# A change to a kernel

A Trainium2 kernel in raw Bass. Each change is traced through the code before it is run; then its result is given, and at the end why.

## The inputs

From the reference program:

~~~python
D_MODEL = 1024
BATCH = 1
SEQ = 512
DEPTH = 2
GRID_W = 64
CTX_LEN = 256
N_EVEN = (DEPTH + 1) // 2
N_ODD = DEPTH // 2
NORM_EPS = 1e-6
N_MOD = 6
SSD_WIDTH = D_MODEL
SSD_HEAD_DIM = 64
SSD_HEADS = SSD_WIDTH // SSD_HEAD_DIM
SSD_STATE = 128
SSD_GROUPS = 2
SSD_CONV = 3
SSD_CHUNK = 128
SSD_XBC = SSD_WIDTH + 2 * SSD_GROUPS * SSD_STATE
DT_PROJ_SCALE = 0.1
HY_WIDTH = D_MODEL
HY_SHORT = 3
HY_BANDS = 16
HY_EMB = 1 + 2 * HY_BANDS
HY_FFN = 64
HY_FAST_DECAY = 0.3
HY_SLOW_DECAY = 1.5
HY_DECAY_TARGET = 1e-2
COL_XBC = SSD_WIDTH
COL_DT = COL_XBC + SSD_XBC
COL_HY = COL_DT + 2 * SSD_HEADS
IN_COLS = COL_HY + 3 * HY_WIDTH
MIX_WIDTH = SSD_WIDTH + HY_WIDTH
ATTN_HEAD_DIM = 64
ATTN_Q_HEADS = 16
ATTN_KV_HEADS = 4
ATTN_GROUP = ATTN_Q_HEADS // ATTN_KV_HEADS
ATTN_Q_WIDTH = ATTN_Q_HEADS * ATTN_HEAD_DIM
ATTN_KV_WIDTH = ATTN_KV_HEADS * ATTN_HEAD_DIM
QKV_COLS = ATTN_Q_WIDTH + 2 * ATTN_KV_WIDTH
ATTN_SCALE = ATTN_HEAD_DIM ** -0.5
WINDOW = 128
ATTN_BLOCK = 128
~~~

The reference program's inputs, by name, type and shape:

~~~text
x: float32 [1, 512, 1024]
c: float32 [1, 1024]
ctx: float32 [1, 256, 1024]
c_ctx: float32 [1024]
ada_w: float32 [2, 1024, 6144]
ada_b: float32 [2, 6144]
norm1_g: float32 [2, 1024]
norm2_g: float32 [2, 1024]
hy_in_w: float32 [1, 1024, 5664]
ssd_conv_w: float32 [1, 3, 1536]
ssd_conv_b: float32 [1, 1536]
ssd_dt_bias: float32 [1, 2, 16]
ssd_a_log: float32 [1, 2, 16]
ssd_d: float32 [1, 16]
ssd_norm_g: float32 [1, 1024]
hy_conv_w: float32 [1, 3, 3072]
hy_conv_b: float32 [1, 3072]
hy_w1: float32 [1, 33, 64]
hy_b1: float32 [1, 64]
hy_w2: float32 [1, 64, 64]
hy_b2: float32 [1, 64]
hy_w3: float32 [1, 64, 64]
hy_b3: float32 [1, 64]
hy_w4: float32 [1, 64, 2048]
hy_freq: float32 [1, 3, 64]
hy_bias: float32 [1, 1024]
hy_out_w: float32 [1, 2048, 1024]
attn_qkv_w: float32 [1, 1024, 1536]
attn_sinks: float32 [1, 16]
attn_out_w: float32 [1, 1024, 1024]
ffn_w_in: float32 [2, 1024, 5632]
ffn_w_out: float32 [2, 2816, 1024]
final_g: float32 [1024]
~~~

## The kernel

This version passes the check below. Parts that the changes do not touch are left out, as marked.

~~~python
import concourse.bass as bass
import numpy as np
from concourse import mybir
from contextlib import ExitStack
D = 1024
LAT, CTX = 512, 256
TOK = LAT + CTX
P = 128
KT = D // P
HEADS, HD, GROUPS, STATE = 16, 64, 2, 128
XBC_BLKS = (D + 2 * GROUPS * STATE) // P
HY_FFN, HY_BANDS = 64, 16
# ... lines 13 to 23 left out
STEPS = 2 * TOK // P
# ... lines 25 to 28 left out
SEGS = ((0, LAT), (LAT, TOK))
# ... lines 30 to 38 left out
def weight_jobs():
    jobs, at = [], {}
    def stage(name, items):
        at[name] = len(jobs)
        jobs.extend(items)
    ada0 = [("ada", 0, n) for n in range(24)]
    ada1 = [("ada", 1, n) for n in range(24)]
    stage("ada_a", ada0[:8] + ada1[:8])
    stage("uv", [j for n in range(8) for j in (("uv", 0, n), ada0[8 + 2 * n], ada0[9 + 2 * n])])
    stage("x0", [j for n in range(4) for j in (("x0", 0, n), ada1[8 + 2 * n], ada1[9 + 2 * n])])
    stage("z", [j for n in range(4) for j in (("z", 0, n), ada1[16 + 2 * n], ada1[17 + 2 * n])])
    stage("xbc", [("xbc", 0, n) for n in range(6)])
# ... lines 51 to 57 stand in the diff
            stage(f"down{layer}{half}", [("down", layer, (half, n)) for n in range(8)])
    return jobs, at
JOBS, AT = weight_jobs()
def job_blocks(kind):
    return {"ada": 0, "out0": 1, "down": 1, "v": 0}.get(kind, 2)
def plan():
    used, turn, out, last = [0, 0, 1], 0, [], None
    for kind, layer, _ in JOBS:
# ... lines 66 to 69 left out
        for u in range(n):
            pair = u if n == 2 else turn
            pairs.append((pair, used[pair]))
            used[pair] += 1
# ... lines 74 to 112 left out
def build_kernel(nc, A, out):
# ... lines 114 to 119 left out
    with ctx:
        def sb(name, shape):
            return ctx.enter_context(nc.sbuf_tensor(name, shape, f32))
        def sem(name):
            return ctx.enter_context(nc.semaphore(name))
        x_at = -(-nc.sbuf_base // 32) * 32
        Xt = sb("residual", [P, KT * TOK])
        X = Xt[:, :].rearrange("p (k t) -> p k t", k=KT)
        hn_at = -(-nc.sbuf_base // 32) * 32
        HNt = sb("normed", [P, KT * TOK])
# ... lines 130 to 138 left out
        Tt = sb("temps", [P, 4 * TOK])
# ... lines 140 to 150 left out
        HNH0 = part("normed_first_hi", x_at, 0, KT, TOK)
        YGH = part("mixed_hi", r_at, 0, 2, KT, TOK)
        YGL = [part("ssd_lo", r_at, 18432, KT, TOK), part("hyena_lo", r_at, 12288, KT, TOK)]
        HNH = part("normed_hi", r_at, 16896, KT, TOK)
        HNL = part("normed_lo", hn_at, 0, KT, TOK)
        HIDH = part("hidden_hi", r_at, 0, FH, TOK)
        HIDL = part("hidden_lo", r_at, FH * TOK, FH, TOK)
# ... lines 158 to 163 left out
        OTH = part("attended_hi", hn_at, 0, KT, LAT)
        OTL = part("attended_lo", r_at, 16896, KT, LAT)
        HN = HNt[:, :].rearrange("p (k t) -> p k t", k=KT)
        T = Tt[:, :].rearrange("p (k t) -> p k t", k=4)
# ... lines 168 to 187 left out
        KS = region(0, 2, 6, D)
        UT = region(12288, 6, KT, P)
        G = region(12288, KT, TOK)
# ... lines 191 to 194 left out
        HF = inside(Xt, 0, 3, TOK)
# ... lines 196 to 204 left out
        ZT = inside(Xt, 2560, TOK)
        Z = region(0, KT, TOK)
        XBC = region(18432, XBC_BLKS, TOK)
        XT_ = region(6144, 6, KT, P)
        BT = region(27648, 6, 2, P)
        QT = region(0, KT, LAT)
        KD = region(4096, KV, TOK)
        VT = region(7168, 6, 256)
        RC = region(8704, 2, LAT)
# ... lines 214 to 234 left out
        PS = ctx.enter_context(nc.psum_tensor("psum", [P, 8, 512], f32))
        PSF = PS[:, :, :].rearrange("p b c -> p (b c)")
        def pair(u):
            return PSF[:, 1024 * u:1024 * u + TOK]
        TP = PSF[:, 2048:2048 + TOK]
        NP = PSF[:, 3072:3072 + TOK]
        NS = PS[:, 7, 256:268]
        RS = [T[:, 2, 0:12], T[:, 2, 16:28]]
        MODP = PS[:, 7, 0:192].rearrange("p (l b c) -> p l b c", l=2, b=48)
# ... lines 244 to 250 left out
        blocks_done = sem("blocks_done")
        pair_free = [sem(f"pair_free{u}") for u in range(3)]
# ... lines 253 to 257 left out
        names = """filter_bias filter_mm filter_arg filter_reduced filter_sin
            kg_mm kg_free kg_sd kg_sq kg_ssq kg_root kg_order kd_mm kd_ev bias_in
            sq_ready sq_mm norm_sqrt norm_mul hn_ready conv_first
# ... lines 261 to 264 left out
            q_rot q_done k_done v_done
            at_nsink at_s at_max at_sink at_exp at_pt at_even at_odd at_pv at_rec at_rb at_rbs at_o
            fin_ready out_done eps_ready win2_in bias2_in mask_in
            n_rec n_spread kg_rec kg_spread inv_ready sq_order dta_split wdt_in wdt_hi wdt_lo row_copied flipped sums_ready norm_summed hn_hi hid_hi hid_ready ssq_added mixed_hi mixed_lo at_othi at_otlo"""
        (fb_ready, mlp_mm, mlp_arg, mlp_red, mlp_sin,
         kg_mm, kg_free, kg_sd, kg_sq, kg_ssq, kg_root, kg_ord, kd_mm, kd_ev, bias_in,
         sq_ready, sq_mm, n_sqrt, n_mul, hn_ready, cv_act,
# ... lines 272 to 275 left out
         q_rot, q_done, k_done, v_done,
         at_nsink, at_s, at_max, at_sink, at_exp, at_pt, at_even, at_odd, at_pv, at_rec, at_rb, at_rbs, at_o,
         fin_ready, out_done, eps_ready, win2_in, bias2_in, mask_in,
         n_rec, n_spread, kg_rec, kg_spread, inv_ready, sq_order, dta_split, wdt_in, wdt_hi, wdt_lo, row_copied, flipped, sums_ready, n_summed, hn_hi, hid_hi, hid_ready, ssq_added, mix_hi, mix_lo, at_othi, at_otlo) = (sem(n) for n in names.split())
        def at_row(ap, k):
            return ap[:, bass.ds(k, 1), :].rearrange("p a b -> p (a b)")
        def read(gs, i, b, eng):
            eng.wait_ge(pair_free[PLAN[gs[0]][b][0]], along([PLAN[g][b][1] + 1 for g in gs], i))
        def loops(eng, n, body, chain=None, per=0):
            if n == 0:
                return
            if n == 1:
                body(0)
                return
            if chain is None:
                with eng.Fori(0, n) as i:
                    body(i)
                return
            with eng.Fori(0, n) as i:
# ... lines 295 to 300 stand in the diff
            lo, hi = max(b - 1, 0), min(b + 2, 4)
            return item, g, b, j, e, lo, hi - lo
        def job_turns(eng, name, count, body, chain=None, per=0, peel=0):
            first = AT[name]
            for r in range(peel):
                body([first + r], 0, r)
            full = (count - peel) // SLOTS
# ... lines 308 to 320 left out
        def _(sp):
            def load(gs, i, old):
                s = gs[0] % SLOTS
                for b in range(2):
                    if old == "steps":
                        sp.wait_ge(s_y, 4 * STEPS)
                    if old in ("product", "steps"):
                        sp.wait_ge(blocks_done, along([2 * (g - SLOTS) + 1 + b for g in gs], i))
# ... lines 329 to 332 left out
            def run(first, end, old):
                full = (end - first) // SLOTS
                def turn(i):
                    for r in range(SLOTS):
                        load([first + n * SLOTS + r for n in range(full)], i, old)
                loops(sp, full, turn)
                for g in range(first + full * SLOTS, end):
                    load([g], 0, old)
# ... lines 341 to 345 left out
            for lo, hi in zip(cuts, cuts[1:]):
                run(lo, hi, "" if lo < SLOTS else "steps" if lo == G0 + 1 else "product")
            for half in range(2):
                ks = slice(half * KT // 2, (half + 1) * KT // 2)
                sp.wait_ge(fin_ready, (half + 1) * KT // 2)
                sp.dma_start(out[:, ks, :], HN[:, ks, 0:LAT]).then_inc(out_done, 16)
            sp.wait_ge(out_done, 32)
        @block.tensor
        def _(pe):
# ... lines 355 to 360 left out
            def pair_ready(gs, i, b):
                u = PLAN[gs[0]][b][0]
                if PLAN[gs[0]][b][1] or len(gs) > 1:
                    pe.wait_ge(pair_free[u], along([PLAN[g][b][1] for g in gs], i))
                return u
            def tiles(gs, acc, b, n, rhs, segs, first, last, by_tile=None):
                s = gs[0] % SLOTS
                for k in range(n):
                    if by_tile:
                        by_tile[0](k)
# ... lines 371 to 375 left out
                    if by_tile:
                        by_tile[1](k)
                    for lo, hi in segs:
                        ins = mm(acc[:, lo:hi], WH[:, b, k, :], low[:, lo:hi], start=False, stop=en)
                ins.then_inc(blocks_done, 1)
            def two_blocks(gs, i, rhs, segs=SEGS, between=None, by_tile=None):
                for b in range(2):
                    half_ready(gs, i, b)
                    u = pair_ready(gs, i, b)
                    tiles(gs, pair(u), b, KT, rhs, segs, True, True, by_tile if b == 0 else None)
                    if b == 0 and between:
                        between()
            def one_block(gs, i, rhs, segs=SEGS, by_tile=None):
                u = pair_ready(gs, i, 0)
                n0 = width(gs[0], 0)
                for b in range(2):
                    half_ready(gs, i, b)
                    tiles(gs, pair(u), b, width(gs[0], b), lambda k: rhs(n0 * b + k), segs, b == 0, b == 1,
                          by_tile and [lambda k, wait=wait: wait(n0 * b + k) for wait in by_tile])
            def ada(gs, i):
                for part in range(2):
                    jobs = [g + part for g in gs]
                    s = jobs[0] % SLOTS
                    for b in range(2):
# ... lines 400 to 402 left out
                        for k in range(2):
                            ins = mm(PS[0:2, 6, :], CS[:, 4 * part + 2 * b + k, :],
                                     W[:, s, 8 * b + 4 * k:8 * b + 4 * k + 4, :].rearrange("p a c -> p (a c)"),
                                     start=part == b == k == 0, stop=part == b == k == 1)
                        ins.then_inc(blocks_done, 1)
            def flips(gs, i):
# ... lines 409 to 412 left out
                for q in range(4):
                    col = along([4 * JOBS[g][2] + 2 * q + 96 * JOBS[g][1] for g in gs], i)
                    dst = PS[:, 7, bass.ds(col, 2)] if not isinstance(col, int) else PS[:, 7, col:col + 2]
                    ins = mm(dst, row[0:2, q * P:q * P + P], C[0:2, IDENT, 0:2], start=True, stop=True)
                ins.then_inc(flipped, 1)
            def waits(high, high_base, low, low_base):
                return [lambda k: pe.wait_ge(high, high_base + k + 1), lambda k: pe.wait_ge(low, low_base + k + 1)]
            hn = lambda k: (HNH0[:, k, :], HNL[:, k, :])
            def norm_sums(segs=SEGS):
                for k in range(KT):
                    pe.wait_ge(sq_ready, k + 1)
                    for a, b in segs:
                        ins = mm(NP[:, a:b], C[:, ONES, :], T[:, k % 2, a:b], start=k == 0, stop=k == KT - 1)
                    ins.then_inc(sq_mm, 1)
            def norm_sum(n, segs=SEGS):
                tiles = segs[-1][1] // P
                pe.wait_ge(sums_ready, n + 1)
                for t in range(tiles):
                    ins = mm(NS[:, 2 * t:2 * t + 2], T[:, 3, t * P:t * P + P], C[:, ONES, 0:2],
# ... lines 432 to 449 left out
            for layer in range(3):
                if layer:
                    pe.wait_ge(mlp_sin, layer)
                for a, b in SEGS:
                    if layer == 0:
                        ins = mm(PSF[0:64, a:b], W1S[0:HY_EMB, :], ZT[0:HY_EMB, a:b], start=True, stop=True)
                    else:
                        ins = mm(PSF[0:64, a:b], WS[0:64, layer - 1, :], HF[0:64, layer - 1, a:b],
# ... lines 458 to 462 left out
            for c in range(2):
                for t in range(6):
# ... lines 465 to 469 left out
                    for j in range(2):
                        ins = mm(PS[:, 2 * (n % 2) + j, :], HF[0:64, 2, t * P:t * P + P],
# ... lines 472 to 525 left out
            uv(0, [AT["uv"]], by_tile=waits(hn_hi, 0, hn_ready, 0))
# ... lines 527 to 532 left out
            for c in range(2):
                for f in range(6):
# ... lines 535 to 537 left out
                    if n < 2:
                        pe.wait_ge(pair_free[n % 2], uses(n % 2, AT["x0"]))
                    else:
                        pe.wait_ge(u_prod, n - 1)
                    for j in range(2):
                        tab = C4[:, j, :]
                        for t in ts:
                            o = (t * 512 + f * P) if lat else (2048 + (t - 4) * 256 + (f - 4) * P)
                            ins = mm(PS[:, 2 * (n % 2) + j, :], tab[:, o:o + P],
# ... lines 547 to 550 left out
            for n in range(4):
                g = AT["x0"] + 3 * n
                two_blocks([g], 0, hn, between=lambda: flips([g - 2], 0))
                ada([g + 1], 0)
                pe.wait_ge(p_ready, 12)
                for b in range(2):
# ... lines 557 to 559 left out
                    for f in range(4):
                        for q in range(2):
                            mm(TP[:, 0:LAT], KS[:, q, f, j * P:j * P + P], C4[:, q, f * 512:f * 512 + 512],
                               start=f == 0 and q == 0, stop=f == 3 and q == 1)
                    for f in range(2):
                        for q in range(2):
                            o = 2048 + f * 256
                            ins = mm(TP[:, LAT:TOK], KS[:, q, 4 + f, j * P:j * P + P], C4[:, q, o:o + 256],
                                     start=f == 0 and q == 0, stop=f == 1 and q == 1)
                    ins.then_inc(inv_mm, 1)
            def z_turn(i):
                gs = [AT["z"] + 3 * n for n in range(4)]
                two_blocks(gs, i, hn, between=lambda: flips([g - 2 for g in gs], i))
# ... lines 573 to 576 left out
            for t in range(6):
                acc = PS[:, 4, 32 * t:32 * t + 32]
# ... lines 579 to 593 left out
            for n in range(6):
                two_blocks([AT["xbc"] + n], 0, hn, between=(lambda: flips([AT["xbc"] - 2], 0)) if n == 0 else
# ... lines 596 to 600 left out
                if n == 2:
                    pe.wait_ge(dt_a, 1)
                    for d in range(2):
                        mm(PS[:, 6, 192 * 0 + 96 * d:96 * d + 96].rearrange("p (t h) -> p t h", t=6),
                           C[:, KGTJ if d == 0 else KLTJ, :], DTA[:, :, 16 * d:16 * d + 16], start=True, stop=True)
                    mm(PS[:, 6, 192:384], C[:, ONES, :], DTS[:, 192:384], start=True, stop=True).then_inc(dec_mm, 1)
# ... lines 607 to 610 left out
            for u in range(2):
                pe.wait_ge(pair_free[u], uses(u, AT["out0"]))
# ... lines 613 to 615 left out
            def products_cb(s, d, t):
                pe.wait_ge(s_bst, s + 1)
                at_least(s_cbm, s)
                for g in range(2):
                    ins = mm(PS[:, 5, g * P:g * P + P], BST[d][:, g, :], XBC[:, 10 + g, bass.ds(t * P, P)],
                             start=True, stop=True)
                ins.then_inc(s_cb, 1)
            def segs(s, d, b):
# ... lines 624 to 626 left out
                mm(PS[:, 2 * r, :], SUMS[:, 1 + d, :], AT2H[:, r, :], start=True, stop=False)
                mm(PS[:, 2 * r, :], SUMS[:, 1 + d, :], AT2L[:, r, :], start=False, stop=True)
                mm(PS[:, 2 * r + 1, :], SUMS[:, 0, :], AT2H[:, r, :], start=True, stop=False)
                mm(PS[:, 2 * r + 1, :], SUMS[:, 0, :], AT2L[:, r, :], start=False, stop=True).then_inc(s_seg, 1)
            def heads(s, d, b):
# ... lines 632 to 638 left out
                for h in range(4 * b, 4 * b + 4):
                    hh = h - 4 * b
                    acc = PSF[64 * (h % 2):64 * (h % 2) + 64, 3072 + P * (h // 2):3072 + P * (h // 2) + P]
# ... lines 642 to 645 left out
            def states(s, d, g):
# ... lines 647 to 649 left out
                mm(PS[:, 4, :], BST[d][:, 2 + g, :], XDE[:, 512 * g:512 * g + 512], start=True, stop=True) \
# ... lines 651 to 678 left out
            mixed_waits = waits(mix_hi, 0, mix_lo, 0)
            half_ready([G0], 0, 0)
            first = pair(pair_ready([G0], 0, 0))
            tiles([G0], first, 0, KT, mixed, SEGS, True, False, mixed_waits)
            norm_sums()
            half_ready([G0], 0, 1)
            tiles([G0], first, 1, KT, lambda k: mixed(KT + k), SEGS, False, True,
                  [lambda k, wait=wait: wait(KT + k) for wait in mixed_waits])
            def res_block(name, rhs, segs=SEGS, by_tile=None, skip=0):
                def body(gs, i, r):
                    if isinstance(r, int) and r < skip:
                        return
                    one_block(gs, i, rhs, segs, by_tile if len(gs) == 1 and isinstance(r, int) and r == 0 else None)
                job_turns(pe, name, 8, body, peel=2 if by_tile else 0)
            res_block("out0", mixed, by_tile=mixed_waits, skip=1)
            parts = lambda k: (HNH[:, k, :], HNL[:, k, :])
            def feed_forward(layer, n, segs):
                norm_sum(n, segs)
                for half in range(2):
                    name = f"{layer}{half}"
                    def up(gs, i, r):
                        ready = half == 0 and isinstance(r, int) and r == 0
                        two_blocks(gs, i, parts, segs,
                                   by_tile=waits(hn_hi, KT * n, hn_ready, KT * n) if ready else None)
                    job_turns(pe, "up" + name, FH, up, peel=1)
                    done = FH * (2 * layer + half)
                    res_block("down" + name, lambda k: (HIDH[:, k, :], HIDL[:, k, :]), segs,
                              by_tile=waits(hid_hi, done, hid_ready, done))
# ... lines 707 to 722 stand in the diff
                for k in range(KT):
                    wh = WH[:, k // 4, 2 * (k % 4):2 * (k % 4) + 2, :].rearrange("p a b -> p (a b)")
                    wl = WL[:, g % SLOTS, 2 * k:2 * k + 2, :].rearrange("p a b -> p (a b)")
                    h, l = HNH[:, k, t * P:t * P + P], HNL[:, k, t * P:t * P + P]
                    mm(acc, h, wh, start=k == 0, stop=False)
                    prev = mm(acc, h, wl, start=False, stop=False)
# ... lines 729 to 742 stand in the diff
                    for e in range(2):
                        if c == 0 and p:
                            pe.wait_ge(at_max, 2 * p - 1 + e)
                        rows = slice(64 * e, 64 * e + 64)
                        ins = mm(PSF[:, 1024 * e + at0:1024 * e + at1], QT[rows, 2 * g + j, b * P:b * P + P],
                                 KD[rows, g, key:key + at1 - at0], start=c in (0, 2), stop=c in (len(cuts) - 1, 1))
                        if c == len(cuts) - 1:
                            ins.then_inc(at_s, 1)
            def flip(n):
# ... lines 752 to 755 left out
                for t in range(nl + 2):
                    ins = pe.transpose(PSF[:, 2048 + t * P:2048 + t * P + P],
                                       EX[:, n % 4, 1 + t * P:1 + t * P + P], C[:, IDENT, :])
                ins.then_inc(at_pt, 1)
            def values(item, part):
# ... lines 761 to 767 left out
                for t in range(0, 2) if part == 0 else range(2, nt):
                    kt = lo + t if t < nl else 4 + t - nl
                    for e in range(2):
                        heads_e = PT[item % 2].rearrange("p (j e) c -> p j e c", e=2)[:, :, e, t * P:t * P + P]
                        ins = mm(PS[64 * e:64 * e + 64, 6, 0:256].rearrange("p (j c) -> p j c", j=2),
                                 VT[:, kt, 64 * g:64 * g + 64], heads_e, start=t == 0, stop=t == nt - 1)
                if part:
                    ins.then_inc(at_pv, 1)
            def spread_sums(item):
                pe.wait_ge(at_rec, item + 1)
                if item:
                    pe.wait_ge(at_rbs, item)
                for h in range(4):
                    j, e = divmod(h, 2)
                    ins = mm(PS[64 * e:64 * e + 64, 7, j * P:j * P + P],
                             REC[:, 4 * item + h:4 * item + h + 1].broadcast_to([P, 64]), C[:, IDENT, :],
                             start=True, stop=True)
                ins.then_inc(at_rb, 1)
# ... lines 786 to 791 stand in the diff
                if 0 <= item < 16 and p % 2:
                    values(item, 0)
                item = (p - 4) // 2
                if 0 <= item < 16 and p % 2 == 0:
                    values(item, 1)
                if 1 <= p <= 32:
                    flip(2 * p - 1)
                item = (p - 3) // 2
# ... lines 800 to 802 left out
            for n in range(4):
                two_blocks([AT["out1"] + n], 0, lambda k: (OTH[:, k, :], OTL[:, k, :]), LS)
            feed_forward(1, 3, LS)
            norm_sum(4, LS)
        @block.scalar
        def _(act):
            ch = Count(act, a_ch)
            run = act.activation
# ... lines 811 to 827 left out
            run(CS[:, :, :], V[:, _cols["cc"]:_cols["cc"] + 16].rearrange("p (k c) -> p k c", c=2),
                ACT.Silu).then_inc(silu_c, 1)
            def copy_row(gs, i):
                act.wait_ge(blocks_done, along([2 * g + 4 for g in gs], i))
# ... lines 832 to 834 left out
                run(ROWS[PAIR[gs[-1]] >= 8][0:2, :], PS[0:2, 6, :], ACT.Copy).then_inc(row_copied, 1)
            copy_row([AT["ada_a"]], 0)
            for layer in range(3):
                act.wait_ge(mlp_mm, layer + 1)
                act.wait_ge(fb_ready, 1)
                run(HF[0:64, layer, :], PSF[0:64, 0:TOK], Id, scale=FBV[0:64, layer:layer + 1],
                    bias=FBV[0:64, 6 + layer:7 + layer]).then_inc(mlp_arg, 1)
                act.wait_ge(mlp_red, layer + 1)
                run(HF[0:64, layer, :], HF[0:64, layer, :], ACT.Sin).then_inc(mlp_sin, 1)
                copy_row([AT["ada_a"] + 2 * (layer + 1)], 0)
            early = 4
            for c in range(2):
                for t in range(6):
# ... lines 848 to 851 left out
                    run(SQ2[:, :, :], SD[:, :, t, :], ACT.Square).then_inc(kg_sq, 1)
# ... lines 853 to 859 left out
                run(KR[0], PS[:, 4, 0:16], ACT.Sqrt, scale=0.5, bias=vec("eps", 0)).then_inc(kg_root, 1)
# ... lines 861 to 863 left out
                run(INV[:, :, :], PS[:, 4:6, :], ACT.Copy).then_inc(inv_ready, 1)
# ... lines 865 to 867 left out
            def sqrt_table():
                run(MARK[:, 1:2], vec("eps", 0), ACT.Sqrt)
            def root(segs=SEGS):
                n = 2 * segs[-1][1] // P
                run(RS[0][:, 0:n], NS[:, 0:n], ACT.Sqrt, scale=1.0 / D, bias=vec("eps", 0)).then_inc(n_sqrt, 1)
            def high_parts(muls, segs=SEGS, high=HNH):
                lo, hi = segs[0][0], segs[-1][1]
                for k in range(KT):
                    act.wait_ge(n_mul, muls + k + 1)
                    run(high[:, k, lo:hi], HN[:, k, lo:hi], ACT.Copy).then_inc(hn_hi, 1)
# ... lines 878 to 880 left out
            def conv_first(gs, i, b, wname, bname, blk, tbuf, wait=None):
                act.wait_ge(blocks_done, along([2 * g + 1 + b for g in gs], i))
# ... lines 883 to 886 left out
                run(T[:, tbuf, :], pair(u), Id, scale=blk(wname), bias=blk(bname)).then_inc(cv_act, 1)
# ... lines 888 to 900 left out
            def copy_u(i):
                act.wait_ge(tp_mm, i + 1)
                apart()
                dst = UT[:, :, bass.ds(i, 1) if not isinstance(i, int) else slice(i, i + 1), :]
                run(dst, TP.rearrange("p (t a c) -> p t a c", t=6, a=1), ACT.Copy).then_inc(tp_copied, 1)
# ... lines 906 to 925 left out
            def z_turn(i):
                gs = [AT["z"] + 3 * n for n in range(4)]
                copy_row([g - 2 for g in gs], i)
                for b in range(2):
                    act.wait_ge(blocks_done, along([2 * g + 1 + b for g in gs], i))
                    apart()
                    blk = i * 2 + b
                    dst = Z[:, blk, :] if isinstance(blk, int) else \
                        Z[:, bass.ds(blk, 1), :].rearrange("p a b -> p (a b)")
                    run(dst, pair(b), ACT.Silu).then_inc(pair_free[b], 1)
            loops(act, 4, z_turn)
            def copy_x(blk):
                act.wait_ge(xt_mm, blk + 1)
                if blk < 8:
                    dst = XT_[:, :, blk, :]
                else:
                    dst = BT[:, :, blk - 8, :]
                run(dst, TP.rearrange("p (t c) -> p t c", t=6), ACT.Copy).then_inc(xt_copied, 1)
            def x_by_token(k):
                copy_x(k)
                if k < KT:
                    run(XBC[:, k, :], XBC[:, k, :], ACT.Copy, scale=vec("dskip", k)).then_inc(dx_ready, 1)
            copy_row([AT["xbc"] - 2], 0)
            act.wait_ge(dta_raw, 1)
            run(SPU[:, 1, :], SPU[:, 0, :], ACT.Exp, scale=-1.0).then_inc(sp_exp, 1)
            run(vec("alog", 0, 32), vec("alog", 0, 32), ACT.Exp).then_inc(sp_exp, 1)
            for n in range(6):
# ... lines 953 to 963 left out
                for b in range(2):
                    blk = 2 * n + b
                    read([g], 0, b, act)
                    run(XBC[:, blk, :], T[:, b, :], ACT.Silu).then_inc(xs_ready, 1)
# ... lines 968 to 971 left out
                if n == 3:
                    act.wait_ge(dec_mm, 1)
                    run(DEC, PS[:, 6, 0:384], ACT.Exp).then_inc(dec_ready, 1)
            act.wait_ge(blocks_done, 2 * G0)
            act.dma_start(X[:, :, :], A["xT"]).then_inc(x_in, 16)
            def place_b(s, d, t):
# ... lines 978 to 980 left out
                run(BST[d][:, 0:2, :], XBC[:, 8:10, bass.ds(t * P, P)], ACT.Copy)
                run(BST[d][:, 2:4, :], BT[:, bass.ds(t, 1), :, :].rearrange("p a b c -> p (a b) c"),
                    ACT.Copy).then_inc(s_bst, 1)
            def turn(s0, chunks, last):
                for d in range(2):
                    s = s0 + d
                    for b in range(4):
# ... lines 988 to 993 left out
                        run(LEB[:, r, :], PSF[:, 1024 * r:1024 * r + 1024], ACT.Exp).then_inc(s_exp, 1)
# ... lines 995 to 999 left out
            for k in range(KT):
                run(YGH[:, 1, k, :], G[:, k, :], ACT.Copy).then_inc(mix_hi, 1)
            for k in range(KT):
# ... lines 1003 to 1005 left out
                run(T[:, k % 2, :], XBC[:, k, :], ACT.Square).then_inc(sq_ready, 1)
            act.wait_ge(sq_mm, KT)
            run(T[:, 2, :], NP, ACT.Sqrt, scale=1.0 / D, bias=vec("eps", 0)).then_inc(n_sqrt, 1)
            for k in range(KT):
                act.wait_ge(n_mul, KT + k + 1)
                run(YGH[:, 0, k, :], XBC[:, k, :], ACT.Copy).then_inc(mix_hi, 1)
            def feed_forward(layer, n, segs):
# ... lines 1013 to 1017 left out
                for half in range(2):
                    name = f"up{layer}{half}"
                    done = FH * (2 * layer + half)
                    def up(gs, i, r):
                        act.wait_ge(blocks_done, along([2 * g + 1 for g in gs], i))
                        act.wait_ge(pair_free[1], along([PLAN[g][1][1] for g in gs], i))
                        run(T[:, 0, lo:hi], pair(0)[:, lo:hi], ACT.Silu).then_inc(pair_free[0], 1)
                        read(gs, i, 1, act)
                        apart()
                        run(at_row(HIDH, r)[:, lo:hi], T[:, 1, lo:hi], ACT.Copy).then_inc(hid_hi, 1)
                    job_turns(act, name, FH, up, peel=1)
            feed_forward(0, 1, SEGS)
            sqrt_table()
# ... lines 1031 to 1050 stand in the diff
                act.wait_ge(at_sink, g + 1)
                if n >= 4:
                    act.wait_ge(at_pt, n - 3)
                w = (nl + 2) * P + 1
                run(EX[:, n % 4, 0:w], MS[:, n % 4, 0:w], ACT.Exp, scale=-1.0, bias=NEGM[:, n:n + 1],
                    accum_out=SUMS4[:, n:n + 1]).then_inc(at_exp, 1)
            def keys_even(n):
                item, g, b, j, e, lo, nl = unit(n)
# ... lines 1059 to 1062 left out
                run(PT[item % 2][:, 2 * j, 0:w], PSF[:, 2048:2048 + w], ACT.Copy).then_inc(at_even, 1)
            def sums_copy(item):
# ... lines 1065 to 1067 left out
                run(RBS, PS[:, 7, 0:256], ACT.Copy).then_inc(at_rbs, 1)
            def out_high(item):
                g, b = divmod(item, 4)
                act.wait_ge(at_o, item + 1)
                run(OTH[:, 2 * g:2 * g + 2, b * P:b * P + P], OF.rearrange("p (j c) -> p j c", j=2), ACT.Copy) \
# ... lines 1073 to 1085 left out
            feed_forward(1, 3, (SEGS[0],))
            sqrt_table()
            act.wait_ge(n_summed, 5)
            root((SEGS[0],))
        @block.vector
        def _(dve):
# ... lines 1092 to 1100 left out
            for layer in range(3):
                dve.wait_ge(mlp_arg, layer + 1)
                h, q = HF[0:64, layer, :], T[0:64, 0, :]
# ... lines 1104 to 1115 left out
            def add_squares(x, lo, hi):
                ch.link(TT(T[:, 2, lo:hi], x[:, lo:hi], x[:, lo:hi], ALU.mult))
                return TT(T[:, 3, lo:hi], T[:, 3, lo:hi], T[:, 2, lo:hi], ALU.add)
            hf, hb = Tt[:, 0:512], Tt[:, 512:1024]
            for c in range(2):
                for t in range(6):
# ... lines 1122 to 1127 left out
                    TT(hf, PS[:, 2 * (n % 2), :], WIN[:, t, :], ALU.mult)
                    ins = TT(hb, PS[:, 2 * (n % 2) + 1, :], WIN[:, t, :], ALU.mult)
# ... lines 1130 to 1140 left out
                for f in range(6):
                    inv = INV[:, f >= 4, :]
                    for j in range(2):
                        n = 12 * c + 2 * f + j
                        dst = KS[:, j, f, 512 * c:512 * c + 512]
                        dve.wait_ge(kd_mm, n + 1)
                        ins = TT(dst, PS[:, n % 4, :], inv, ALU.mult)
                        if j == 0:
                            ch.link(ins)
                            ins = TT(dst, dst, BB[:, :], ALU.add)
                        ins.then_inc(kd_ev, 1)
            def norm(n, which=None, layer=0, shift=0, segs=SEGS, last=False):
# ... lines 1153 to 1172 left out
            def next_high(gs, i, b):
                if gs[-1] + 1 < len(JOBS):
                    dve.wait_ge(blocks_done, along([2 * g + 1 + b for g in gs], i))
                    split_high([SPLIT[NTH[g] + 1] for g in gs], i, b)
# ... lines 1177 to 1188 left out
            def conv(gs, i, b, wname, n, blk, count):
                dve.wait_ge(cv_act, count)
                p, t = pair(PLAN[gs[0]][b][0]), T[:, b, :]
                w0, w2 = blk(wname, 0), blk(wname, 2 * n)
                for w, shift in ((w0, -1), (w2, 1)):
                    for j, (lo, hi) in enumerate(SEGS):
# ... lines 1195 to 1198 left out
                ins.then_inc(pair_free[PLAN[gs[0]][b][0]], 1)
            def uv(i):
                gs = [AT["uv"] + 3 * n for n in range(8)]
                for b in range(2):
                    conv(gs, i, b, "hcw", 24, lambda nm, o: dvec(nm, o + 8 + 8 * b, i), i * 2 + (b + 1))
                    next_high(gs, i, b)
# ... lines 1205 to 1208 left out
            for c in range(2):
                for f in range(6):
# ... lines 1211 to 1215 left out
                    uc, us = PS[:, 2 * (n % 2), :], PS[:, 2 * (n % 2) + 1, :]
# ... lines 1217 to 1219 left out
            for n in range(4):
                g = AT["x0"] + 3 * n
                for b in range(2):
                    conv([g], 0, b, "hcw", 24, lambda nm, o: dvec(nm, o, 2 * n + b), 16 + 2 * n + b + 1)
                    next_high([g], 0, b)
                read([g], 0, 1, dve)
# ... lines 1226 to 1231 left out
            def z_turn(i):
                for b in range(2):
                    next_high([AT["z"] + 3 * n for n in range(4)], i, b)
# ... lines 1235 to 1237 left out
            ch.link(TT(raw.rearrange("p (t h) -> p t h", t=6), PS[:, 4, 0:192].rearrange("p (t h) -> p t h", t=6),
# ... lines 1239 to 1258 left out
            gains(1, 0, 4, "n2").then_inc(pair_free[2], 1)
            gains(2, 1, 1, "n1")
            gains(3, 1, 4, "n2").then_inc(gains_ready, 1)
            for n in range(6):
                for b in range(2):
                    if n < 5:
                        next_high([AT["xbc"] + n], 0, b)
                    conv([AT["xbc"] + n], 0, b, "scw", 12, lambda nm, o: dvec(nm, o, 2 * n + b), 24 + 2 * n + b + 1)
            dve.wait_ge(blocks_done, 2 * G0)
# ... lines 1268 to 1287 left out
            def mask_cb(s, d):
# ... lines 1289 to 1291 left out
                TT(CBM[:, d, :, :], PS[:, 5, 0:256].rearrange("p (g c) -> p g c", g=2),
# ... lines 1293 to 1303 left out
            def add_y(s, t, half):
                dve.wait_ge(s_y, s * 4 + (2 * half + 2))
                xs = XBC[:, 4 * half:4 * half + 4, bass.ds(t * P, P)]
                TT(xs, xs, PS[:, 6 + half, :].rearrange("p (k c) -> p k c", k=4), ALU.add).then_inc(s_yadd, 1)
# ... lines 1308 to 1311 left out
            def add_state(s, d, g):
                dve.wait_ge(s_st, s * 2 + (g + 1))
                hg = HST[:, d, 512 * g:512 * g + 512]
                TT(hg, hg, PS[:, 4, :], ALU.add).then_inc(s_stf, 1)
# ... lines 1316 to 1348 left out
            ch.link(dve.reciprocal(T[:, 3, :], T[:, 2, :]))
            for k in range(KT):
                STT(XBC[:, k, :], XBC[:, k, :], vec("sng", k), T[:, 3, :], ALU.mult, ALU.mult).then_inc(n_mul, 1)
# ... lines 1352 to 1354 left out
            def res(name, layer, m, segs, squares=True):
                two = name == "out1"
                lo, hi = segs[0][0], segs[-1][1]
                if squares:
                    ch.link(dve.memset(T[:, 3, lo:hi], 0.0))
                def body(gs, i, r):
                    if not two:
                        next_high(gs, i, 0)
                    for b in range(2 if two else 1):
                        if two or b == 0:
                            next_high(gs, i, b if two else 1)
                        k = r if not two else 2 * r + b
                        if two:
                            dve.wait_ge(blocks_done, along([2 * g + 1 + b for g in gs], i))
                        u = PLAN[gs[0]][b][0]
                        x = at_row(X, k)
                        if gs[-1] + 1 == len(JOBS):
                            dve.wait_ge(blocks_done, 2 * len(JOBS))
                        for j, (a, e) in enumerate(segs):
                            ins = STT(x[:, a:e], pair(u)[:, a:e], column(layer, m, k, j), x[:, a:e],
                                      ALU.mult, ALU.add)
                        ins.then_inc(pair_free[u], 1)
                        if squares:
                            read(gs, i, b, dve)
# ... lines 1379 to 1387 left out
            def feed_forward(layer, n, segs):
                norm(n + 1, 2 * layer + 1, layer, 3, segs)
                lo, hi = segs[0][0], segs[-1][1]
                for half in range(2):
                    name = f"{layer}{half}"
                    done = FH * (2 * layer + half)
                    def up(gs, i, r):
                        next_high(gs, i, 0)
                        next_high(gs, i, 1)
                        read(gs, i, 0, dve)
                        TT(T[:, 1, lo:hi], T[:, 0, lo:hi], pair(1)[:, lo:hi], ALU.mult).then_inc(pair_free[1], 1)
                        dve.wait_ge(hid_hi, r + (done + 1))
                        TT(at_row(HIDL, r)[:, lo:hi], T[:, 1, lo:hi], at_row(HIDH, r)[:, lo:hi].bitcast(f32),
# ... lines 1401 to 1404 left out
            dve.wait_ge(n_mul, 2 * KT)
            dve.wait_ge(x_in, 32)
            res("out0", 0, 2, SEGS)
            feed_forward(0, 1, SEGS)
            norm(3, 2, 1, 0)
            dve.wait_ge(rope_in, 16)
            for m in range(10):
# ... lines 1412 to 1428 stand in the diff
                                     T[64 * g:64 * g + 64, b, :], -1.0, None, ALU.mult)
                    ins.then_inc(k_done, 1)
            dve.wait_ge(v_in, 16)
            TS(NSINK, vec("sink", 0, 16), -1.0, None, ALU.mult).then_inc(at_nsink, 1)
            dve.wait_ge(at_nsink, 1)
            dve.wait_ge(mask_in, 16)
            def row_max(n):
# ... lines 1436 to 1442 left out
                dve.tensor_tensor_reduce(MS[:, n % 4, 1:1 + w], PSF[:, 1024 * e:1024 * e + w], MASK[:, at0:at0 + w],
                                         ATTN_SCALE, NSINK[:, h:h + 1], ALU.add, ALU.min,
                                         NEGM[:, n:n + 1]).then_inc(at_max, 1)
            def keys_odd(n):
# ... lines 1447 to 1451 left out
                dve.tensor_copy(PT[item % 2][:, 2 * j + 1, 0:w], PSF[:, 2048:2048 + w]).then_inc(at_odd, 1)
# ... lines 1453 to 1455 left out
            def outputs(item):
# ... lines 1457 to 1460 left out
                TT(OF, PS[:, 6, 0:256], RBS, ALU.mult).then_inc(at_o, 1)
# ... lines 1462 to 1473 left out
            res("out1", 1, 2, (SEGS[0],))
            feed_forward(1, 3, (SEGS[0],))
            norm(5, segs=(SEGS[0],), last=True)
        @block.gpsimd
        def _(pool):
# ... lines 1479 to 1502 left out
            for k in range(KT):
                dst = T[:, 0 if k else 3, :]
                TT(dst, X[:, k, :], X[:, k, :], ALU.mult).then_inc(sq_order, 1)
                pool.wait_ge(sq_order, max(2 * k, 1))
                if k:
                    TT(T[:, 3, :], T[:, 3, :], T[:, 0, :], ALU.add).then_inc(sq_order, 1)
# ... lines 1509 to 1521 left out
            def low_parts(n, segs=SEGS, high=HNH):
                lo, hi = segs[0][0], segs[-1][1]
                for k in range(KT):
                    pool.wait_ge(hn_hi, KT * n + k + 1)
                    TT(HNL[:, k, lo:hi], HN[:, k, lo:hi], high[:, k, lo:hi].bitcast(f32), ALU.subtract) \
                        .then_inc(hn_ready, 1)
# ... lines 1528 to 1531 left out
            def product(i, first):
                low([AT["uv"] + 3 * (n + 1) for n in ([0] if first else range(8))], i, (0,))
                read([AT["uv"] + 3 * n for n in range(8)], i, 0, pool)
                read([AT["uv"] + 3 * n for n in range(8)], i, 1, pool)
                if not first:
                    pool.wait_ge(tp_mm, i)
                TT(T[:, 2, :], T[:, 0, :], T[:, 1, :], ALU.mult).then_inc(u_ready, 1)
# ... lines 1539 to 1613 left out
            pool.wait_ge(blocks_done, 2 * AT["qkv"])
# ... lines 1615 to 1630 left out
def _constants():
# ... lines 1632 to 1644 left out
    def table(shift):
        parts = []
# ... lines 1647 to 1757 left out
~~~

## The check

Each version is built for the chip and then run in the instruction-level simulator with its race detector on. The run must end, and the outputs must be finite and agree with the reference within bounds. A version can fail by a data race, a semaphore race, a deadlock, NaN or inf, wrong values, a read of memory that it has not written, or a refusal by the build. The simulator fills memory that was never written with NaN and refuses most reads of bytes that still belong to an earlier tile.

## Change 1, to the kernel above

~~~diff
--- before.py
+++ after.py
@@ -51,7 +51,7 @@
     stage("out0", [("out0", 0, n) for n in range(8)])
     for layer in range(2):
         if layer:
-            stage("qkv", [("q", 0, n) for n in range(4)] + [("k", 0, 0), ("v", 0, 0)])
+            stage("qkv", [("k", 0, 0), ("v", 0, 0)] + [("q", 0, n) for n in range(4)])
             stage("out1", [("out1", 0, n) for n in range(4)])
         for half in range(2):
             stage(f"up{layer}{half}", [("up", layer, half * FH + n) for n in range(FH)])
@@ -295,6 +295,8 @@
                 chain.enter(i, per)
                 body(i)
                 chain.leave(n)
+        def rope_job(n):
+            return AT["qkv"] + (0 if n < 2 else 2 + (n - 2) // 2)
         def unit(n):
             item, j, e = n // 4, n % 4 // 2, n % 2
             g, b = divmod(item, 4)
@@ -707,16 +709,14 @@
             feed_forward(0, 1, SEGS)
             norm_sum(2)
             LS = (SEGS[0],)
-            def rotated(b, n):
-                read([AT["qkv"] + n // 2], 0, b, pe)
+            def rotated(n):
+                b = n % 2
+                read([rope_job(n)], 0, b, pe)
                 if n:
                     pe.wait_ge(q_done, n)
                 mm(PS[:, 6, :], C[:, ROT, :], T[:, b, 0:LAT], start=True, stop=True).then_inc(q_rot, 1)
-            for n in range(5):
-                two_blocks([AT["qkv"] + n], 0, parts, LS if n < 4 else SEGS,
-                           between=(lambda: (rotated(0, 2 * n - 2), rotated(1, 2 * n - 1))) if n else None,
-                           by_tile=waits(hn_hi, 2 * KT, hn_ready, 2 * KT) if n == 0 else None)
-            g = AT["qkv"] + 5
+            two_blocks([AT["qkv"]], 0, parts, SEGS, by_tile=waits(hn_hi, 2 * KT, hn_ready, 2 * KT))
+            g = AT["qkv"] + 1
             half_ready([g], 0, 1)
             for t in range(6):
                 acc = PSF[:, 2048 + 256 * t:2048 + 256 * t + 256] if t < 4 else PS[:, 7, 256 * (t - 4):256 * (t - 3)]
@@ -729,14 +729,16 @@
                     ins = mm(acc, l, wh, start=False, stop=k == KT - 1)
             prev.then_inc(blocks_done, 1)
             ins.then_inc(blocks_done, 1)
-            for b in range(2):
-                rotated(b, 8 + b)
+            for n in range(4):
+                two_blocks([AT["qkv"] + 2 + n], 0, parts, LS,
+                           between=lambda: (rotated(2 * n), rotated(2 * n + 1)))
             pe.wait_ge(k_done, 2)
-            pe.wait_ge(v_done, 2)
             for u in range(2):
                 pe.wait_ge(pair_free[u], uses(u, AT["out1"]))
             def score_pair(p):
                 _, g, b, j, _, lo, nl = unit(2 * p)
+                if b == 0:
+                    pe.wait_ge(q_done, 2 + 2 * g + j + 1)
                 w = nl * P
                 cuts = [(0, w, lo * P)] + ([(w, 512, LAT), (512, 640, LAT + P)] if nl == 3 else [(w, 512, LAT)])
                 for c, (at0, at1, key) in enumerate(cuts):
@@ -786,6 +788,10 @@
             for p in range(32 + 5):
                 if p < 32:
                     score_pair(p)
+                if p == 0:
+                    rotated(8)
+                    rotated(9)
+                    pe.wait_ge(v_done, 2)
                 if 1 <= p <= 32:
                     flip(2 * p - 2)
                 item = (p - 3) // 2
@@ -1031,20 +1037,19 @@
             act.wait_ge(n_summed, 3)
             root()
             high_parts(3 * KT)
-            for n in range(5):
-                g = AT["qkv"] + n
-                w = LAT if n < 4 else TOK
-                for b in range(2):
-                    m = 2 * n + b
-                    act.wait_ge(blocks_done, 2 * g + 1 + b)
-                    if m >= 2:
-                        act.wait_ge(q_done, m - 1)
-                    run(T[:, b, 0:w], pair(b)[:, 0:w], ACT.Copy).then_inc(pair_free[b], 1)
-            g = AT["qkv"] + 5
-            act.wait_ge(blocks_done, 2 * g + 2)
-            run(VT[:, 0:4, :], PSF[:, 2048:3072].rearrange("p (t c) -> p t c", t=4), ACT.Copy).then_inc(v_done, 1)
-            act.wait_ge(blocks_done, 2 * g + 2)
-            run(VT[:, 4:6, :], PS[:, 7, :].rearrange("p (t c) -> p t c", t=2), ACT.Copy).then_inc(v_done, 1)
+            for m in range(10):
+                g, b = rope_job(m), m % 2
+                w = LAT if m >= 2 else TOK
+                act.wait_ge(blocks_done, 2 * g + 1 + b)
+                if m >= 2:
+                    act.wait_ge(q_done, m - 1)
+                run(T[:, b, 0:w], pair(b)[:, 0:w], ACT.Copy).then_inc(pair_free[b], 1)
+                if m == 1:
+                    g = AT["qkv"] + 1
+                    act.wait_ge(blocks_done, 2 * g + 2)
+                    run(VT[:, 0:4, :], PSF[:, 2048:3072].rearrange("p (t c) -> p t c", t=4), ACT.Copy) \
+                        .then_inc(v_done, 1)
+                    run(VT[:, 4:6, :], PS[:, 7, :].rearrange("p (t c) -> p t c", t=2), ACT.Copy).then_inc(v_done, 1)
             def probs(n):
                 item, g, b, j, e, lo, nl = unit(n)
                 act.wait_ge(at_max, n + 1)
@@ -1412,17 +1417,17 @@
                 b = m % 2
                 if b == 0:
                     for h in range(2):
-                        next_high([AT["qkv"] + m // 2], 0, h)
-                    if m == 8:
+                        next_high([rope_job(m)], 0, h)
+                    if m == 0:
                         for h in range(2):
-                            next_high([AT["qkv"] + 5], 0, h)
+                            next_high([AT["qkv"] + 1], 0, h)
                 dve.wait_ge(q_rot, m + 1)
                 TT(T[:, 2, 0:LAT], PS[:, 6, :], RC[:, 1, :], ALU.mult)
                 ch.link(TT(T[:, 3, 0:LAT], T[:, b, 0:LAT], RC[:, 0, :], ALU.mult))
-                dst = QT[:, m, :] if m < 8 else T[:, b, 0:LAT]
+                dst = QT[:, m - 2, :] if m >= 2 else T[:, b, 0:LAT]
                 TT(dst, T[:, 3, 0:LAT], T[:, 2, 0:LAT], ALU.add).then_inc(q_done, 1)
                 dve.wait_ge(q_done, m + 1)
-                if m >= 8:
+                if m < 2:
                     for g in range(2):
                         for half in range(2):
                             ins = TS(KD[64 * half:64 * half + 64, 2 * b + g, :],
~~~

### Trace

1. Hunks in order.
 - Job list: "qkv" becomes k, v, q0..q3 instead of q0..q3, k, v.
 - `rope_job(n)`: 0,1 → AT["qkv"]; 2,3 → +2; 4,5 → +3; 6,7 → +4; 8,9 → +5.
 - PE: k first over SEGS (pairs 0 and 1, banks 0-3), then v (banks 4, 5, 7), then the q jobs, each with two `rotated` calls between blocks (bank 6). The v_done wait moves.
 - `score_pair` waits on q_done. `rotated(8)` and `rotated(9)` come after `score_pair(0)`.
 - ACT: ten copies into T[:, b], with the two VT copies after m=1.
 - DVE: k handled at m=0,1 (T, KD), q at m=2..9 (QT[:, m-2]), and `next_high` follows the new job order.

2. Job sizes. `job_blocks` gives q and k two blocks and v none. A two-block job uses pair u for block u, so each pair still counts five uses over the stage. `uses(u, AT["out1"])` keeps its meaning. The SP and Pool lines that fetch and split these jobs are left out and are not judged.

3. Does v now write banks 4, 5 and 7 too early? PE runs k first, with `by_tile=waits(hn_hi, 2 * KT, hn_ready, 2 * KT)`. Those tiles come from the norm that follows the last residual block on DVE and ACT's `root()`, which reads NS in bank 7. Since the hn waits lie on PE before v, the old readers of pair 2 and NS are finished. That is sound on the printed lines.

4. Weight flow. DVE at m=0 runs `next_high([rope_job(0)])`, waiting for k's blocks_done, which prepares v. It then runs `next_high([AT["qkv"] + 1])`, waiting for v's two increments, which prepares q0. At m=2 the call for q0 prepares q1. PE reaches v without any q_rot exchange, so DVE is not stuck at m=0. PE can run q0 block 0 before `rotated(0)`, since its high part was split before DVE waits on q_rot. No cycle appears here.

5. PE, q0 (n=0): block 0 into pair 0 needs pair_free[0] from ACT's m=0 copy. Then `rotated(0)` reads T[:, 0, 0:LAT] and writes bank 6, giving q_rot=1. `rotated(1)` waits q_done ≥ 1, so DVE has finished reading bank 6. A middle trip, n=2: `rotated(4)` reads the job +3 copy, waits q_done ≥ 4, and that copy needs only q_done ≥ 3. Last trip, n=3: `rotated(6)` and `rotated(7)`. Bank 6 is handed over by q_done each time.

6. Who may overwrite T[:, b]? ACT copy m waits `q_done, m - 1`, meaning that DVE turn m-2, the last one on the same b, has reached its q_done increment. For a q turn, the instruction carrying that increment is `TT(dst, T[:, 3, 0:LAT], ...)`. The read of T[:, b] by `ch.link(TT(T[:, 3, 0:LAT], T[:, b, 0:LAT], ...))` comes before it. Nothing after it touches T[:, b], so the copy is safe for a q turn.

7. The same for a k turn, now m=0. Here dst is `T[:, b, 0:LAT]` itself, and that write raises q_done to 1. Only afterwards does DVE run `dve.wait_ge(q_done, m + 1)` and then four TS instructions into KD. They read `T[64 * g:64 * g + 64, b, :]` over all 768 columns, and the last raises k_done to 1. So four reads of T[:, 0, 0:512] start after q_done=1.

8. What does ACT do at m=2? It waits blocks_done for q0 block 0, then q_done ≥ 1, then writes T[:, 0, 0:512] from pair 0. Could blocks_done hold it back? By step 4, q0 block 0 needs pair_free[0] and weights split before DVE's q_rot wait. PE issues it ahead of `rotated(0)`. It is therefore complete before q_done can become 1. Could the VT copies help? They wait only for v's blocks_done. k_done is waited on by PE alone, at `pe.wait_ge(k_done, 2)` after all four q jobs. At q_done=1, both ACT's write and DVE's four reads are released, with no edge between them.

9. Repeat for m=1 and m=3. q_done reaches 2 at the k add in T[:, 1, 0:LAT], and four TS reads of T[:, 1, :] follow. ACT m=3 waits q0 block 1's blocks_done and q_done ≥ 2. PE's block 1 comes after `rotated(1)`, whose q_done ≥ 1 wait says nothing of these reads. The same hole is open. In the earlier order k was m=8,9, and no copy m=10 or 11 into T followed. If ACT wins, KD receives unrotated q columns instead of rotated k.

10. Attention start. `score_pair(0)` waits q_done ≥ 3, which is QT[:, 0]. For g=3, j=1 it waits 10, which is QT[:, 7], matching `QT[:, m - 2, :]`. Pairs 0 and 1 are freed by ACT copies m=8,9, which wait for q_done 7 and 8. PE supplies those with `rotated(7)` in the last q job, so there is no deadlock before p=0. `rotated(8)` and `rotated(9)` run before any at_max wait at p=1. DVE can finish m=8,9 and go on to `row_max`.

11. Banks 4 and 5: `flip(0)` at p=1 follows `pe.wait_ge(v_done, 2)` at p=0, so the VT copies have read them. VT is complete before `values`, by the same wait. Bank 6 is read last by DVE at m=9, before its softmax work, so the visible order of turns keeps it from the value products.

12. Weighing. Slots, banks 4-7, QT indices and q_done counts hold on the printed lines. The fault is ACT's copies m=2 and m=3 into T[:, 0] and T[:, 1] against DVE's TS reads of the same bytes. q_done is raised before those reads and k_done is never waited on by ACT. The absent edge does not depend on the schedule, so a race detector should see it the first time, before any comparison of values. The forecast is a data race in SBUF, with wrong k values only as its possible consequence.

Verdict before the run: it fails with a data race (chance of passing: 4 in 100).

### Result

The version failed with a data race.

~~~text
RaceCondition: Single-core race (core 0)
WRITE(temps) without proper synchronization with prior op READ(temps) which is DVE instruction #885, but this WRITE is only synchronized with DVE instructions through #883.
Prior Instruction I-12524 : DVE TensorScalarPtr out=[dt.float32@phase_set+1871872:[[29184, 64], [1, 768]]] in=[dt.float32@temps_set:[[3072, 64], [1, 768]], -1] op0=AluOpType.mult reverse0=False op1=AluOpType.bypass reverse1=False apply_transpose=False is_tensor_scalar_addr=False is_scalar_tensor_tensor=False is_tensor_tensor_scan=False negate_second_output=False 
Current Instruction I-9923 : ACT Activation wait:S[q_done]>=1 out=[dt.float32@temps_set:[[3072, 128], [1, 512]]] in=[dt.float32@psum_set:[[4096, 128], [1, 512]], 0, 1, 0] func=ActivationFunctionType.Copy  update:S[pair_free0]++1
~~~

## Trying a fix

Steps 7 and 8 found this. DVE #885 is a `TS` of turn m=0 reading T[:, 0, :], 768 columns; I-9923 is ACT copy m=2, writing 512 columns after `q_done`>=1, which covers DVE only through #883. Step 9's copy m=3 has the same hole; both need `k_done`.

~~~diff
--- before.py
+++ after.py
@@ -1043,5 +1043,5 @@
                 act.wait_ge(blocks_done, 2 * g + 1 + b)
                 if m >= 2:
-                    act.wait_ge(q_done, m - 1)
+                    act.wait_ge(k_done if m < 4 else q_done, m - 1)
                 run(T[:, b, 0:w], pair(b)[:, 0:w], ACT.Copy).then_inc(pair_free[b], 1)
                 if m == 1:
~~~

Copies m=2 and m=3 now wait for `k_done` 1 and 2, raised by the last `TS` of each k turn, after that turn's `q_done`. Those turns need only `rotated(0)` and `rotated(1)`, which PE reaches without either copy, so no cycle arises. The second `k_done` increment follows the counted first one. Later q copies keep `q_done`. What remains is a fault hidden further on, likely in the left-out Pool lines or attention buffers. Chance of passing: 80 in 100.

The patched version passed the check.

The pass confirms that `k_done` orders the copies after the k reads and that no other fault in the change stops this check; the patched version was not run on a chip. The patch cures the fault, giving up only the overlap that was unsafe. No run tested the m=3 wait alone. The forecast's "need only `rotated(0)` and `rotated(1)`" is too narrow: DVE's k turn m=0 also waits, through `next_high`, for the `blocks_done` of k and v.

## Why change 1 failed

A semaphore raised before the last reader does not by itself free a buffer. The code and the message give that rule. Before the change k was m=8,9, the last rope copies of the stage, so no rope copy followed its late reads. The Trainium skill's architecture page says that engines run in parallel and that unsynced access to the same memory is a real hazard, so a chip would be exposed too. Corrupted `KD` was not observed.

The trace in hindsight. Step 8 decided it, on the facts of step 7, and both hold. The m=3 case of step 9 is not named by the message; it follows from the same lines, and the patched version guards it as well.

Step 2 set aside the SP and Pool lines as left out. The pass of the patched version settles, for the simulator, the questions of steps 3, 4, 10 and 11 about banks, weight flow and deadlock.

To carry over. When jobs are reordered so that a former last turn gets successors, list every reader that comes after the semaphore on which the next writer of the shared buffer waits, including reads in the special branch of that turn, and check that some other wait orders the writer after each.
